# Splitting the shared SBUF scratch pool into a narrow and a wide pool, with the mLSTM value tiles re-laid out to fit

A Trainium2 kernel in Tile, reviewed for correctness before it was run.

## The reference

~~~python
import jax, jax.numpy as jnp
from jax import lax
import numpy as np
D_MODEL = 1024
BATCH = 1
SEQ = 1024
DEPTH = 2
MEM_LEN = 256
EPS = 1e-6
MIX_WIDTH = D_MODEL
ML_HEADS = 4
ML_WIDTH = MIX_WIDTH // 2
ML_HD = ML_WIDTH // ML_HEADS
ML_CHUNK = 64
RG_WIDTH = MIX_WIDTH - ML_WIDTH
RG_BLOCKS = 4
RG_BW = RG_WIDTH // RG_BLOCKS
RG_CONV = 4
RG_C = 8.0
IN_COLS = 4 * ML_WIDTH + 2 * ML_HEADS + 2 * RG_WIDTH
SW_HEADS = 16
SW_KV_HEADS = 4
SW_HD = D_MODEL // SW_HEADS
SW_GROUP = SW_HEADS // SW_KV_HEADS
SW_WINDOW = 128
SW_BLOCK = 128
QKV_COLS = (SW_HEADS + 2 * SW_KV_HEADS) * SW_HD
ROPE_THETA = 10000.0
X_HEADS = 4
X_HD = D_MODEL // X_HEADS
D_FF = 4 * D_MODEL
N_EVEN = (DEPTH + 1) // 2
N_ODD = DEPTH // 2
kernel_name = 'hybrid_mlstm_rglru_swa_sink_block'
def rms_norm(x, g):
    xf = x.astype(jnp.float32)
    y = xf * lax.rsqrt(jnp.mean(xf * xf, axis=-1, keepdims=True) + EPS)
    return (y * g.astype(jnp.float32)).astype(x.dtype)
def rotary(t, positions):
    d = t.shape[-1]
    half = d // 2
    inv = jnp.power(ROPE_THETA, -jnp.arange(half, dtype=jnp.float32) * 2.0 / d)
    ang = positions.astype(jnp.float32)[..., None] * inv
    cos = jnp.cos(ang)[:, :, None, :]
    sin = jnp.sin(ang)[:, :, None, :]
    t1 = t[..., :half].astype(jnp.float32)
    t2 = t[..., half:].astype(jnp.float32)
    return jnp.concatenate([t1 * cos - t2 * sin, t2 * cos + t1 * sin], axis=-1).astype(t.dtype)
def mlstm_chunkwise(q, k, v, i_pre, f_pre):
    B, S, H, dh = q.shape
    nc = S // ML_CHUNK
    f32 = jnp.float32
    def to_chunks(t):
        t = t.astype(f32).reshape((B, nc, ML_CHUNK) + t.shape[2:])
        return jnp.moveaxis(t, (1, 3), (0, 2))
    qc = to_chunks(q)
    kc = to_chunks(k) * (dh ** -0.5)
    vc = to_chunks(v)
    logi = to_chunks(i_pre)
    logf = to_chunks(jax.nn.log_sigmoid(f_pre.astype(f32)))
    causal = jnp.tril(jnp.ones((ML_CHUNK, ML_CHUNK), dtype=bool))
    def step(carry, inp):
        C, n, m = carry
        qb, kb, vb, li, lf = inp
        b = jnp.cumsum(lf, axis=-1)
        dmat = b[..., :, None] - b[..., None, :] + li[..., None, :]
        dmat = jnp.where(causal, dmat, -jnp.inf)
        m_t = jnp.maximum(b + m[..., None], jnp.max(dmat, axis=-1))
        decay_prev = jnp.exp(b + m[..., None] - m_t)
        s = jnp.einsum('bhtd,bhsd->bhts', qb, kb) * jnp.exp(dmat - m_t[..., None])
        num = jnp.einsum('bhts,bhsd->bhtd', s, vb) + decay_prev[..., None] * jnp.einsum('bhtd,bhde->bhte', qb, C)
        den = jnp.sum(s, axis=-1) + decay_prev * jnp.einsum('bhtd,bhd->bht', qb, n)
        h = num / jnp.maximum(jnp.abs(den), jnp.exp(-m_t))[..., None]
        b_last = b[..., -1]
        g = b_last[..., None] - b + li
        m_new = jnp.maximum(b_last + m, jnp.max(g, axis=-1))
        w_prev = jnp.exp(b_last + m - m_new)
        w_s = jnp.exp(g - m_new[..., None])
        C_new = w_prev[..., None, None] * C + jnp.einsum('bhs,bhsd,bhse->bhde', w_s, kb, vb)
        n_new = w_prev[..., None] * n + jnp.einsum('bhs,bhsd->bhd', w_s, kb)
        return (C_new, n_new, m_new), h
    init = (jnp.zeros((B, H, dh, dh), f32), jnp.zeros((B, H, dh), f32), jnp.zeros((B, H), f32))
    _, hs = lax.scan(step, init, (qc, kc, vc, logi, logf))
    hs = jnp.moveaxis(hs, (0, 2), (1, 3))
    return hs.reshape(B, S, H * dh)
def rg_lru_branch(rx, conv_w, conv_b, rg_wa, rg_ba, rg_wx, rg_bx, rg_lambda):
    B, S, _ = rx.shape
    xc = lax.conv_general_dilated(rx, conv_w[:, None, :], window_strides=(1,),
                                  padding=[(RG_CONV - 1, 0)],
                                  dimension_numbers=('NWC', 'WIO', 'NWC'),
                                  feature_group_count=RG_WIDTH) + conv_b
    xb = xc.reshape(B, S, RG_BLOCKS, RG_BW)
    r = jax.nn.sigmoid((jnp.einsum('bsnc,ncd->bsnd', xb, rg_wa).reshape(B, S, RG_WIDTH) + rg_ba).astype(jnp.float32))
    i = jax.nn.sigmoid((jnp.einsum('bsnc,ncd->bsnd', xb, rg_wx).reshape(B, S, RG_WIDTH) + rg_bx).astype(jnp.float32))
    log_a = -RG_C * r * jax.nn.softplus(-rg_lambda.astype(jnp.float32))
    a = jnp.exp(log_a)
    u = jnp.sqrt(-jnp.expm1(2.0 * log_a)) * (i * xc.astype(jnp.float32))
    def combine(e1, e2):
        a1, b1 = e1
        a2, b2 = e2
        return a1 * a2, a2 * b1 + b2
    _, h = lax.associative_scan(combine, (a, u), axis=1)
    return h
def mlstm_rglru_mixer(u, w_in, b_if, conv_w, conv_b, rg_wa, rg_ba, rg_wx, rg_bx, rg_lambda, w_out):
    B, S, _ = u.shape
    z = u @ w_in
    q, k, v, o, gif, rx, ry = jnp.split(z, [ML_WIDTH, 2 * ML_WIDTH, 3 * ML_WIDTH, 4 * ML_WIDTH,
                                            4 * ML_WIDTH + 2 * ML_HEADS,
                                            4 * ML_WIDTH + 2 * ML_HEADS + RG_WIDTH], axis=-1)
    gif = gif + b_if
    i_pre, f_pre = gif[..., :ML_HEADS], gif[..., ML_HEADS:]
    hm = mlstm_chunkwise(q.reshape(B, S, ML_HEADS, ML_HD), k.reshape(B, S, ML_HEADS, ML_HD),
                         v.reshape(B, S, ML_HEADS, ML_HD), i_pre, f_pre)
    y_a = jax.nn.sigmoid(o) * hm.astype(u.dtype)
    h_rg = rg_lru_branch(rx, conv_w, conv_b, rg_wa, rg_ba, rg_wx, rg_bx, rg_lambda)
    y_b = jax.nn.gelu(ry) * h_rg.astype(u.dtype)
    return jnp.concatenate([y_a, y_b], axis=-1) @ w_out
def sliding_window_sink_attention(u, positions, w_qkv, sinks, w_o):
    B, S, _ = u.shape
    qkv = u @ w_qkv
    q, k, v = jnp.split(qkv, [SW_HEADS * SW_HD, (SW_HEADS + SW_KV_HEADS) * SW_HD], axis=-1)
    q = rotary(q.reshape(B, S, SW_HEADS, SW_HD), positions).reshape(B, S, SW_KV_HEADS, SW_GROUP, SW_HD)
    k = rotary(k.reshape(B, S, SW_KV_HEADS, SW_HD), positions)
    v = v.reshape(B, S, SW_KV_HEADS, SW_HD)
    pad = ((0, 0), (SW_BLOCK, 0), (0, 0), (0, 0))
    kp = jnp.pad(k, pad)
    vp = jnp.pad(v, pad)
    nb = S // SW_BLOCK
    r = jnp.arange(SW_BLOCK)[:, None]
    c = jnp.arange(2 * SW_BLOCK)[None, :]
    diff = r + SW_BLOCK - c
    band = (diff >= 0) & (diff < SW_WINDOW)
    sink = sinks.astype(jnp.float32).reshape(SW_KV_HEADS, SW_GROUP)[None, :, :, None]
    scale = SW_HD ** -0.5
    def block(j):
        start = j * SW_BLOCK
        qb = lax.dynamic_slice_in_dim(q, start, SW_BLOCK, axis=1)
        kb = lax.dynamic_slice_in_dim(kp, start, 2 * SW_BLOCK, axis=1)
        vb = lax.dynamic_slice_in_dim(vp, start, 2 * SW_BLOCK, axis=1)
        s = jnp.einsum('blkgd,bckd->bkglc', qb, kb).astype(jnp.float32) * scale
        valid = band & (start + c - SW_BLOCK >= 0)
        s = jnp.where(valid, s, -jnp.inf)
        m = jnp.maximum(jnp.max(s, axis=-1), sink)
        p = jnp.exp(s - m[..., None])
        den = jnp.sum(p, axis=-1) + jnp.exp(sink - m)
        ob = jnp.einsum('bkglc,bckd->blkgd', p, vb.astype(jnp.float32))
        ob = ob / jnp.moveaxis(den, -1, 1)[..., None]
        return ob.astype(u.dtype)
    out = lax.map(block, jnp.arange(nb))
    out = jnp.moveaxis(out, 0, 1).reshape(B, S, SW_HEADS * SW_HD)
    return out @ w_o
def memory_cross_attention(u, mem, g_mem, w_q, w_kv, w_o):
    B, S, _ = u.shape
    M = mem.shape[1]
    q = (u @ w_q).reshape(B, S, X_HEADS, X_HD)
    kv = (rms_norm(mem, g_mem) @ w_kv).reshape(B, M, 2, X_HEADS, X_HD)
    k, v = kv[:, :, 0], kv[:, :, 1]
    s = jnp.einsum('bshd,bmhd->bhsm', q, k).astype(jnp.float32) * (X_HD ** -0.5)
    p = jax.nn.softmax(s, axis=-1)
    o = jnp.einsum('bhsm,bmhd->bshd', p.astype(v.dtype), v).reshape(B, S, D_MODEL)
    return o @ w_o
def squared_relu_mlp(u, w1, w2):
    return jnp.square(jax.nn.relu(u @ w1)) @ w2
def setup_inputs(seed: int = 0) -> dict:
    key = jax.random.key(seed)
    ks = iter(jax.random.split(key, 40))
    def nrm(shape, scale):
        return jax.random.normal(next(ks), shape, jnp.float32) * scale
    def gains(n):
        return 1.0 + nrm((n, D_MODEL), 0.02)
    x = nrm((BATCH, SEQ, D_MODEL), 1.0)
    mem = nrm((BATCH, MEM_LEN, D_MODEL), 1.0)
    positions = jnp.broadcast_to(jnp.arange(SEQ, dtype=jnp.int32)[None, :], (BATCH, SEQ))
    ev_w_in = nrm((N_EVEN, D_MODEL, IN_COLS), D_MODEL ** -0.5)
    ev_b_if = jnp.concatenate([nrm((N_EVEN, ML_HEADS), 0.1),
                               jnp.linspace(3.0, 6.0, ML_HEADS)[None, :] + nrm((N_EVEN, ML_HEADS), 0.01)], axis=-1)
    ev_conv_w = nrm((N_EVEN, RG_CONV, RG_WIDTH), RG_CONV ** -0.5)
    ev_conv_b = nrm((N_EVEN, RG_WIDTH), 0.01)
    ev_rg_wa = nrm((N_EVEN, RG_BLOCKS, RG_BW, RG_BW), RG_BW ** -0.5)
    ev_rg_ba = nrm((N_EVEN, RG_WIDTH), 0.01)
    ev_rg_wx = nrm((N_EVEN, RG_BLOCKS, RG_BW, RG_BW), RG_BW ** -0.5)
    ev_rg_bx = nrm((N_EVEN, RG_WIDTH), 0.01)
    a_c = jax.random.uniform(next(ks), (N_EVEN, RG_WIDTH), jnp.float32, 0.9, 0.999)
    a_base = a_c ** (1.0 / RG_C)
    ev_rg_lambda = jnp.log(a_base) - jnp.log1p(-a_base)
    ev_w_out = nrm((N_EVEN, MIX_WIDTH, D_MODEL), MIX_WIDTH ** -0.5)
    od_w_qkv = nrm((N_ODD, D_MODEL, QKV_COLS), D_MODEL ** -0.5)
    od_sinks = nrm((N_ODD, SW_HEADS), 1.0)
    od_w_o = nrm((N_ODD, SW_HEADS * SW_HD, D_MODEL), (SW_HEADS * SW_HD) ** -0.5)
    return {
        'x': x, 'mem': mem, 'positions': positions,
        'ev_w_in': ev_w_in, 'ev_b_if': ev_b_if, 'ev_conv_w': ev_conv_w, 'ev_conv_b': ev_conv_b,
        'ev_rg_wa': ev_rg_wa, 'ev_rg_ba': ev_rg_ba, 'ev_rg_wx': ev_rg_wx, 'ev_rg_bx': ev_rg_bx,
        'ev_rg_lambda': ev_rg_lambda, 'ev_w_out': ev_w_out,
        'od_w_qkv': od_w_qkv, 'od_sinks': od_sinks, 'od_w_o': od_w_o,
        'g_mix_pre': gains(DEPTH), 'g_mix_post': gains(DEPTH),
        'g_x_pre': gains(DEPTH), 'g_x_post': gains(DEPTH), 'g_mem': gains(DEPTH),
        'w_xq': nrm((DEPTH, D_MODEL, D_MODEL), D_MODEL ** -0.5),
        'w_xkv': nrm((DEPTH, D_MODEL, 2 * D_MODEL), D_MODEL ** -0.5),
        'w_xo': nrm((DEPTH, D_MODEL, D_MODEL), D_MODEL ** -0.5),
        'g_ff_pre': gains(DEPTH), 'g_ff_post': gains(DEPTH),
        'w_ff1': nrm((DEPTH, D_MODEL, D_FF), D_MODEL ** -0.5),
        'w_ff2': nrm((DEPTH, D_FF, D_MODEL), D_FF ** -0.5),
    }
def reference(x, mem, positions, ev_w_in, ev_b_if, ev_conv_w, ev_conv_b, ev_rg_wa, ev_rg_ba,
              ev_rg_wx, ev_rg_bx, ev_rg_lambda, ev_w_out, od_w_qkv, od_sinks, od_w_o,
              g_mix_pre, g_mix_post, g_x_pre, g_x_post, g_mem, w_xq, w_xkv, w_xo,
              g_ff_pre, g_ff_post, w_ff1, w_ff2):
    h = x
    for l in range(DEPTH):
        u = rms_norm(h, g_mix_pre[l])
        if l % 2 == 0:
            e = l // 2
            u = mlstm_rglru_mixer(u, ev_w_in[e], ev_b_if[e], ev_conv_w[e], ev_conv_b[e],
                                  ev_rg_wa[e], ev_rg_ba[e], ev_rg_wx[e], ev_rg_bx[e],
                                  ev_rg_lambda[e], ev_w_out[e])
        else:
            o = l // 2
            u = sliding_window_sink_attention(u, positions, od_w_qkv[o], od_sinks[o], od_w_o[o])
        h = h + rms_norm(u, g_mix_post[l])
        u = memory_cross_attention(rms_norm(h, g_x_pre[l]), mem, g_mem[l], w_xq[l], w_xkv[l], w_xo[l])
        h = h + rms_norm(u, g_x_post[l])
        u = squared_relu_mlp(rms_norm(h, g_ff_pre[l]), w_ff1[l], w_ff2[l])
        h = h + rms_norm(u, g_ff_post[l])
    return h
_drawn_inputs = setup_inputs
def setup_inputs(seed=0):
    import zlib
    import numpy as np
    out = dict(_drawn_inputs(seed))
    spreads = {}
    factors = {'ev_rg_ba': 30.377,
     'ev_rg_bx': 8.0,
     'od_sinks': 3.996,
     'g_mix_post': 3.372,
     'g_x_pre': 4.102,
     'g_x_post': 3.645,
     'g_ff_pre': 3.942,
     'g_ff_post': 4.115}
    for name, (base, spread) in spreads.items():
        noise = np.random.default_rng([zlib.crc32(name.encode()), seed]).standard_normal(out[name].shape)
        drawn = base * np.exp(spread * noise) if base else spread * noise
        out[name] = __import__('jax').numpy.asarray(drawn.astype(out[name].dtype))
    for name, factor in factors.items():
        out[name] = (out[name] * factor).astype(out[name].dtype)
    return out
~~~

## The kernel before

This version passed the check below.

Parts that the change does not touch are left out, as marked.

~~~python
import heapq
from contextlib import ExitStack
import numpy as np
import concourse.bass as bass
import concourse.tile as tile
from concourse import mybir
from concourse._compat import with_exitstack
F32 = mybir.dt.float32
F32R = mybir.dt.float32r
I32 = mybir.dt.int32
AF = mybir.ActivationFunctionType
ALU = mybir.AluOpType
AX = mybir.AxisListType
P = 128
D = 1024
S = 1024
EPS = 1e-6
NEG = -1.0e30
TPH = 4
HALF = 512
NWR = 3
NW = 5
NU = 4
NX = 35
NH = 4
XW = 520
NG = 3
NT = 5
RATIO = (0.0, 0.0)
UD, MD = 14.0, 13.0
SD, SG = 14.5, 9.5
TD, TG = 6.0, 3.5
XD, XG = 14.0, 6.0
WP = (0, 0, 0, 0)
C1, C2, C3, C4 = 3.5, 3.0, 4.5, 2.0
CP = 2
MID = (2, 2)
AHEAD = 0
FINE = 1
EARLY = (2, 2, 2)
ATT_ENG = (1, 1, 1)
K1D, K2D = 2.5, 5.0
RC, RE = 5.0, 2.0
E1, E2, E3, E4 = 8.5, 0.0, 0.0, 1.0
N1 = 6.0
Q1, Q2, Q3 = 4.0, 8.0, 6.0
B1, B2, B3 = 4.0, 4.0, 1.5
A1, A2, A3 = 1.5, 6.0, 6.0
GS = 5.5
RG, RS, RS0 = 6.5, 14.0, 8.0
D1, D2, D3, D4 = 7.0, 3.0, 5.5, 15.5
@with_exitstack
def trunk(ctx: ExitStack, tc, a, out, stop=99):
    nc = tc.nc
    act = nc.scalar.activation
    vec = nc.vector
    pool = nc.gpsimd
    last_of = {}
    def ordered(key, ins):
        if key in last_of:
            tc.add_manual_dep(
                ins.ins,
                last_of[key],
                mybir.DependencyInfo(mybir.DependencyClass.NoSync, mybir.DependencyReason.DATA),
                reason="order",
            )
        last_of[key] = ins.ins.name
        return ins
    in_order = [True]
    def mm(*ar, **kw):
        ins = nc.tensor.matmul(*ar, **kw)
        return ordered("pe", ins) if in_order[0] else ins
    def transpose(**kw):
        ins = nc.tensor.transpose(**kw)
        return ordered("pe", ins) if in_order[0] else ins
    cp = ctx.enter_context(tc.tile_pool(name="cp", bufs=1))
    sm = ctx.enter_context(tc.tile_pool(name="sm", bufs=1))
    wp = ctx.enter_context(tc.tile_pool(name="wp", bufs=1))
    up = ctx.enter_context(tc.tile_pool(name="up", bufs=NU))
    hp_ = ctx.enter_context(tc.tile_pool(name="hp", bufs=NH))
    xp = ctx.enter_context(tc.tile_pool(name="xp", bufs=NX))
    pg = ctx.enter_context(tc.tile_pool(name="pg", bufs=NG, space=bass.MemoryType.PSUM))
    pt = ctx.enter_context(tc.tile_pool(name="pt", bufs=NT, space=bass.MemoryType.PSUM))
    dp = ctx.enter_context(tc.tile_pool(name="dp", bufs=1, space=bass.MemoryType.DRAM))
    ctr = [0]
    def nm(s):
        ctr[0] += 1
        return f"{s}{ctr[0]}"
    clock = [0.0]
    pend = []
    busy = [False]
    credit = [0.0]
    ratio = [0.0]
    def defer(d, fn):
        ctr[0] += 1
        heapq.heappush(pend, (clock[0] + d, ctr[0], fn))
    def due():
        if busy[0]:
            return
        busy[0] = True
        while pend and pend[0][0] <= clock[0]:
            heapq.heappop(pend)[2]()
        busy[0] = False
    todo, loaded, parts = [], [], []
    la = [1]
    def load_ahead(n):
        while todo and len(loaded) < n:
            loaded.append(todo.pop(0))
            loaded[-1][0]()
    def fill(begin=True):
        while True:
            if begin and len(parts) < 2 + 1 and (todo or loaded):
                load_ahead(1)
# ... lines 114 to 121 left out
            else:
                return False
            clock[0] += c
            due()
            return True
    def pe(us):
        clock[0] += us
        if busy[0]:
            return
        due()
        credit[0] += us * ratio[0]
        while credit[0] > 0:
            c0 = clock[0]
            if not fill():
                break
            credit[0] -= clock[0] - c0
    def in_steps(gen, n, d):
        def step():
            for _ in range(n):
                if next(gen, step) is step:
                    return
            defer(d, step)
        step()
    def drain(use=True):
        while pend:
            if use and pend[0][0] > clock[0] and fill():
                continue
            clock[0] = max(clock[0], pend[0][0])
            due()
        while fill(False):
            pass
    def X(shape=(P, HALF), dt=F32, n="x"):
        assert int(np.prod(shape[1:])) <= XW
        return xp.tile(list(shape), dt, tag="x", name=nm(n))
    def H(n="h"):
        return hp_.tile([P, D], F32, tag="h", name=nm(n))
    def U(shape=(P, 8, HALF), n="u"):
        return up.tile(list(shape), F32R, tag="u", name=nm(n))
    def G(n="g"):
        return pg.tile([P, HALF], F32, tag="g", name=nm(n))
    def T(n="t"):
        return pt.tile([P, HALF], F32, tag="t", name=nm(n))
    def small(w, n="s", bufs=4):
        return sm.tile([P, w], F32, tag=f"sm{w}_{bufs}", name=nm(n), bufs=bufs)
    def f(ap):
        return ap.bitcast(F32)
    def split(h, l, src, eng=None):
        act(out=h, in_=src, func=AF.Copy)
        (eng or vec).tensor_tensor(out=l, in0=src, in1=f(h), op=ALU.subtract)
    def table(**kw):
        return ordered("table", act(**kw))
    def bc(ap, shape):
        return ap.to_broadcast(shape)
    def load_h(src, i):
        h = H("h")
        nc.sync.dma_start(out=h, in_=src[i * P : (i + 1) * P, :])
        return h
    cst = cp.tile([P, 288], F32, name="cst")
    nc.sync.dma_start(out=cst, in_=a["consts"][:, 0:288])
    ident = cst[:, 0:128]
# ... lines 182 to 190 left out
    def columns(rows, n):
        ps = T()
        transpose(out=ps[:, 0:n], in_=rows[0:n], identity=ident[0:n, 0:n])
        t = cp.tile([P, n], F32, name=nm("col"))
# ... lines 195 to 211 left out
    def gain(ap, in_w=False):
        g = wp.tile([P, D], F32, tag="wr", name=nm("gain"), bufs=NWR) if in_w else H("gain")
# ... lines 214 to 217 left out
    def normalise(h, ss, where):
        if where == "x":
            un = [X(n="un"), X(n="un")]
        else:
            un = h if where == "h" else H("un")
            un = [un[:, 0:HALF], un[:, HALF:D]]
        r = rsqrt(ss, "rs")
        act(out=un[0], in_=h[:, 0:HALF], func=AF.Copy, scale=r)
        vec.tensor_scalar(out=un[1], in0=h[:, HALF:D], scalar1=r, scalar2=None, op0=ALU.mult)
        return un
    def transposed(un, dsts):
        for n in range(2):
            ps = T("tr")
            for k in range(4):
                transpose(out=ps[:, k * P : (k + 1) * P], in_=un[n][:, k * P : (k + 1) * P], identity=ident)
            for g, uh, ul in dsts:
                t = X((P, 4, P), F32, "ut")
# ... lines 235 to 238 left out
                act(out=uh[:, q], in_=t, func=AF.Copy)
                pool.tensor_tensor(out=ul[:, q], in0=t, in1=f(uh[:, q]), op=ALU.subtract)
        pe(0.9)
    left = {}
    def pre_norm(h, g, u, t, delay, where=None):
# ... lines 244 to 247 left out
        def norm():
            un = normalise(h, ss, where)
            defer(delay, lambda: rest(un))
        def rest(un):
            transposed(un, [(g, u[0][:, :, c], u[1][:, :, c])])
            left[id(u)] -= 1
        defer(N1, norm)
# ... lines 255 to 278 left out
    def load_raw(src, shape):
        raw = wp.tile([P, *shape], F32, tag="wr", name=nm("wr"), bufs=NWR)
        srcs = src if isinstance(src, list) else [src]
        n = P // len(srcs)
        for i, q in enumerate(srcs):
            ordered("w", nc.sync.dma_start(out=raw[i * n : (i + 1) * n], in_=q))
        return raw
    def load_w(src, shape, raw=None):
        raw = load_raw(src, shape) if raw is None else raw
        w = wp.tile([P, 2, *shape], F32R, tag="w", name=nm("w"), bufs=NW)
        wcount[0] += 1
# ... lines 290 to 300 left out
    def mm3(ps, lh, ll, rh, rl, start, stop):
        mm(ps, lhsT=lh, rhs=rh, start=start, stop=False)
        mm(ps, lhsT=lh, rhs=rl, start=False, stop=False)
        mm(ps, lhsT=ll, rhs=rh, start=False, stop=stop)
    def proj_T(w, u, n=HALF, ps=None):
        ps = G() if ps is None else ps
# ... lines 307 to 310 left out
    def proj_tok(ws, u, t, ps=None):
        ps = G() if ps is None else ps
        k, K = 0, sum(w.shape[2] for w in ws)
        for w in ws:
            for j in range(w.shape[2]):
                c = slice(t * P, (t + 1) * P)
                mm3(ps, u[0][:, k, c], u[1][:, k, c], w[:, 0, j], w[:, 1, j], k == 0, k == K - 1)
                k += 1
                tick(k, K, 0.65 * ws[0].shape[3] / HALF)
        return ps
    def w_out(W, q, n, paired):
# ... lines 322 to 326 left out
        return [v[q // 2, e, :, i] for e in range(2)]
    def out_proj(W, y, g, hsrc, hdst, half, after=None, lhs=None, paired=False, early=()):
        ya = []
        g = gain(g)
        sy = small(16, "sy", 1)
        for n in range(2):
            ws = list(early) if n == 0 else []
            ws += [load_w(w_out(W, q, n, paired), (2, HALF)) for q in range(len(ws), 4)]
            pss = [None] * TPH
# ... lines 336 to 340 left out
            for t in range(TPH):
# ... lines 342 to 347 left out
                if n == 0:
                    yg, ss = X(n="y0"), sy[:, 2 * t : 2 * t + 2]
                    act(out=yg, in_=ps, func=AF.Copy)
                    post_half(yg, yg, g, ss, 0, pool)
                    ya.append((yg, ss))
                else:
                    yg, ss = X(n="y1"), ya[t][1]
# ... lines 355 to 359 left out
    def proj_lhs(ws, lhs, ks=None, ps=None):
        ps = G() if ps is None else ps
        K = len(lhs)
        for k in range(K) if ks is None else ks:
            j = ws[0].shape[2]
            w = ws[k // j]
            mm3(ps, lhs[k][0], lhs[k][1], w[:, 0, k % j], w[:, 1, k % j], k == 0, k == K - 1)
# ... lines 367 to 369 left out
    hd = [dp.tile([S, D], F32, name=f"h{i}") for i in range(5)] + [out[0]]
    memv = dp.tile([2, D, D], F32, name="memv")
    kvd = dp.tile([2, 2 * D, 256], F32, name="kvd")
# ... lines 373 to 383 left out
    def memory_rows():
        gcol.append(columns(gmem, 16))
        for n in range(2):
            for mt in range(2):
# ... lines 388 to 392 left out
    def memory_scale():
        rxs = []
        for mt in range(2):
# ... lines 396 to 398 left out
            r = rsqrt(ss, "rs")
            rx = X((P, P), F32, "rx")
            vec.tensor_copy(rx, r.broadcast_to([P, P]))
            rxs.append(rx)
        return rxs
    def memory_rbc(rxs):
# ... lines 405 to 408 left out
        vec.tensor_copy(rb, ps[:, 0:256])
        rbc.append(rb)
    def memory_kv(l, c):
        ps = G()
# ... lines 413 to 416 left out
        def out():
            t = X((P, 2, 256), F32, "kv")
            vec.tensor_tensor(
                out=t, in0=ps.rearrange("p (c m) -> p c m", c=2), in1=rbc[0][:, None, :].broadcast_to([P, 2, 256]), op=ALU.mult
# ... lines 421 to 428 left out
    memory_T(1, pool)
    kv_out.append(memory_kv(0, 2))
    mask_prev = cp.tile([P, P], F32, name="mask_prev")
    nc.sync.dma_start(out=mask_prev, in_=a["consts"][:, 288:416])
    mask_prevT = cp.tile([P, P], F32, name="mask_prevT")
    nc.sync.dma_start(out=mask_prevT, in_=a["consts"][:, 416:544])
    neg = cp.tile([P, 1], F32, name="neg")
    pool.memset(neg, NEG)
    ones4 = cp.tile([4, P], F32, name="ones4")
    pool.memset(ones4, 1.0)
    onez = cp.tile([P, 2], F32, name="onez")
# ... lines 440 to 453 left out
    b_if = cp.tile([4, 2], F32, name="b_if")
    nc.sync.dma_start(out=b_if[:, 0:1], in_=a["ev_b_if"][0, 0:4].rearrange("(p o) -> p o", o=1))
    nc.sync.dma_start(out=b_if[:, 1:2], in_=a["ev_b_if"][0, 4:8].rearrange("(p o) -> p o", o=1))
    sinkb = cp.tile([P, 16], F32, name="sinkb")
# ... lines 458 to 467 left out
    for fn in kv_out:
        fn()
    gcol.append(columns(grow, 48))
    vcol = columns(vrow, 32)
    for c in (4, 6, 8):
        memory_kv(0, c)()
    lam = vcol[:, 28:32]
    le, lp = cp.tile([P, 4], F32, name="le"), cp.tile([P, 4], F32, name="lp")
# ... lines 476 to 479 left out
    cs = cp.tile([P, 4], F32, name="cs")
# ... lines 481 to 483 left out
    cs2 = cp.tile([P, 4], F32, name="cs2")
# ... lines 485 to 490 left out
    def memory_products(l):
        W_o = a["w_xo"][l]
        kv = {}
        def v_group(h, n):
            st = {}
            def load():
                if n == 0:
                    kv[h] = kv_head(l, D + h * 256)
                st["raw"] = load_raw(w_rows(W_o, 2 * h, 2, n * HALF, HALF), (2, HALF))
            def start():
                w = st["w"] = wp.tile([P, 2, 2, HALF], F32R, tag="w", name=nm("w"), bufs=NW)
                split(w[:, 0], w[:, 1], st["raw"])
                return 0.0
            def part(mt):
                w, vT = st["w"], kv[h]
                ps = G()
                m = slice(mt * P, (mt + 1) * P)
# ... lines 508 to 516 left out
    def cross(l, half, u, hsrc, hdst, after, mid):
# ... lines 518 to 520 left out
        def scores(h, q, kT, i):
            ps = T("sc")
            p3 = ps.rearrange("p (t m) -> p t m", t=2)
            for j in range(2):
                c = slice((2 * i + j) * P, (2 * i + j + 1) * P)
                for k in range(2):
                    mm3(p3[:, j], q[k][0][:, c], q[k][1][:, c], kT[0][:, k], kT[1][:, k], k == 0, k == 1)
            st = small(8, "cx")
            mx, nmx, den, rc = st[:, 0:2], st[:, 2:4], st[:, 4:6], st[:, 6:8]
            vec.tensor_reduce(out=mx, in_=p3, op=ALU.max, axis=AX.X)
            vec.tensor_scalar(out=nmx, in0=mx, scalar1=-1.0 / 16.0, scalar2=None, op0=ALU.mult)
            p = X((P, 2, 256), F32, "p")
            for j in range(2):
                act(out=p[:, j], in_=p3[:, j], func=AF.Exp, scale=1.0 / 16.0, bias=nmx[:, j : j + 1], accum_out=den[:, j : j + 1])
            def norm():
                vec.reciprocal(out=rc, in_=den)
# ... lines 537 to 539 left out
            def stage():
                pT = T("ptr")
                for j in range(2):
                    for k in range(2):
                        transpose(out=pT[:, (2 * j + k) * P : (2 * j + k + 1) * P], in_=p[:, j, k * P : (k + 1) * P], identity=ident)
                ph, pl = X(dt=F32R, n="pTh"), X(dt=F32R, n="pTl")
                split(ph, pl, pT)
                for j in range(2):
# ... lines 548 to 554 left out
        for h in range(4):
# ... lines 556 to 559 left out
            for c in range(2):
                ps = proj_T(load_w(w_cols(W_q, h * 256 + c * P), (8, P)), u)
                qh, ql = X(dt=F32R, n="qh"), X(dt=F32R, n="ql")
                split(qh, ql, ps)
                q.append((qh, ql))
                pe(0)
            for i in range(2):
                defer(C1 + C4 * i, lambda h=h, q=q, kT=kT, i=i: scores(h, q, kT, i))
        out_proj(memv[l], None, a["g_x_post"][l], hsrc, hdst, half, after, lhs)
    def mlp(l, u, hsrc, hdst, after):
        W1, W2 = a["w_ff1"][l], a["w_ff2"][l]
        acc = [[None, None] for _ in range(8)]
        wpool[0] = 0
        g = None
        for c in range(8):
            hid = [[None, None] for _ in range(4)]
            ng = 4 if c == 0 else 2
            for n0 in range(0, 4, ng):
                ws = [load_w(w_cols(W1, (4 * c + n0 + j) * P), (8, P)) for j in range(ng)]
                for half in range(2):
                    if c == 0:
                        ready(u[half])
                    for j in range(ng):
                        ps = proj_T(ws[j], u[half])
                        r = H(n="rl")[:, 0:HALF]
                        act(out=r, in_=ps, func=AF.Relu)
                        vec.tensor_tensor(out=r, in0=ps, in1=r, op=ALU.mult)
                        hh, hl = X(dt=F32R, n="hh"), X(dt=F32R, n="hl")
                        split(hh, hl, r)
                        hid[n0 + j][half] = (hh, hl)
                        pe(0)
            def w2(n):
                return [load_w(w_rows(W2, 4 * c + 2 * q, 2, n * HALF, HALF), (2, HALF)) for q in range(2)]
            def tile_out(t, n, ws):
                lhs = []
                for k in range(4):
                    hh, hl = hid[k][t // 4]
                    s = slice((t % 4) * P, (t % 4 + 1) * P)
                    lhs.append((hh[:, s], hl[:, s]))
                ps = proj_lhs(ws, lhs)
                if c == 0:
                    acc[t][n] = X(n="acc")
                    act(out=acc[t][n], in_=ps, func=AF.Copy)
                else:
                    vec.tensor_tensor(out=acc[t][n], in0=ps, in1=acc[t][n], op=ALU.add)
                pe(0)
            if c < 7:
                for n in range(2):
                    ws = w2(n)
                    for t in range(8):
                        tile_out(t, n, ws)
            else:
                g = gain(a["g_ff_post"][l], True)
                wn = [w2(0), w2(1)]
                sy = small(16, "sy", 1)
                order = [(t, n) for t in range(8) for n in range(2)]
                if after is not None:
                    order[8:] = [(t, n) for n in range(2) for t in range(4, 8)]
                for t, n in order:
                    ss = sy[:, 2 * t : 2 * t + 2]
                    tile_out(t, n, wn[n])
                    post_half(acc[t][n], acc[t][n], g, ss, n, pool)
                    if n == 1:
                        h = post_norm(acc[t], ss, hsrc, hdst, t)
                        if after is not None:
                            after(t, h)
    W_in = a["ev_w_in"][0]
    rxc = cp.tile([P, 4, 3], F32, name="rxc")
    pool.memset(rxc, 0.0)
    hc = cp.tile([P, 4], F32, name="hc")
    pool.memset(hc, 0.0)
    mcar = cp.tile([4, 1], F32, name="mcar")
# ... lines 632 to 646 left out
    def gates(half, u, wg):
        gs = {}
        ps = G()
        for k in range(8):
            for i in range(2):
                mm(ps[0:100], lhsT=wg[k // 4][:, k % 4], rhs=u[i][:, k], start=k + i == 0, stop=k + i == 8)
        clock[0] += 3.5
        xi, xf, e, q = row("xi"), row("xf"), row("e"), row("q")
# ... lines 655 to 665 left out
        def decay():
            vec.scalar_tensor_tensor(out=q, in0=xf, scalar=0.0, in1=q, op0=ALU.min, op1=ALU.subtract)
            b, rk, am = e, X((P, HALF), F32, "rk"), row("am")
            pool.memset(rk, 0.0)
            av = rk[0:4]
            for c in range(4):
                vec.tensor_tensor_scan(
                    out=c3(b)[:, c], data0=c3(q)[:, c], data1=c3(q)[:, c], initial=0.0, op0=ALU.add, op1=ALU.bypass
                )
            vec.tensor_tensor(out=av, in0=xi, in1=b, op=ALU.subtract)
            for c in range(4):
                vec.tensor_tensor_scan(
# ... lines 678 to 680 left out
        def chain(b, rk, av, am):
# ... lines 682 to 689 left out
            M = am
# ... lines 691 to 695 left out
        def exps(sq, b, rk, av, M, mp, mpb):
            Mlast = c3(M)[:, :, P - 1 : P]
            pool.tensor_tensor(out=c3(xi), in0=c3(av), in1=Mlast.broadcast_to([4, 4, P]), op=ALU.subtract)
            table(out=rk[32:36], in_=xi, func=AF.Exp)
            pool.tensor_tensor(out=xf, in0=b, in1=M, op=ALU.add)
            table(out=rk[64:68], in_=xf, func=AF.Exp, scale=-1.0)
            pool.tensor_tensor(out=c3(q), in0=mpb, in1=c3(M), op=ALU.subtract)
            table(out=rk[96:100], in_=q, func=AF.Exp)
            wpv, wpd = sq[:, 16:20], sq[:, 32:48]
            vec.tensor_tensor(out=wpv, in0=mp[:, 0:4], in1=c3(M)[:, :, P - 1], op=ALU.subtract)
            table(out=wpv, in_=wpv, func=AF.Exp)
            vec.tensor_tensor(
                out=wpd.rearrange("p (h c) -> p h c", h=4),
                in0=wpv[:, None, :].broadcast_to([4, 4, 4]),
                in1=ident[0:4, 0:4, None].broadcast_to([4, 4, 4]),
                op=ALU.mult,
            )
            defer(3 * GS, lambda: gates_out(gs, wpd, rk))
        defer(GS, poly)
        return gs
    def gates_out(gs, wpd, rk):
        ps = T()
        mm(ps[:, 0:16], lhsT=ones4, rhs=wpd, start=True, stop=True)
        wpb = small(16, "wpb", 2)
        vec.tensor_copy(wpb, ps[:, 0:16])
        ps = T()
        for c in range(4):
            transpose(out=ps[:, c * P : (c + 1) * P], in_=rk[:, c * P : (c + 1) * P], identity=ident)
        gt = X((P, 4, P), F32, "gt")
        vec.tensor_copy(gt, ps.rearrange("p (c t) -> p c t", t=P))
        gs["gt"], gs["wpb"] = gt, wpb
        pe(0.6)
    def v_pair(u, hp):
        ws = [load_w(w_rows(W_in, 4 * q, 4, 1024 + hp * 256, 256), (4, 256)) for q in range(2)]
        vs = []
        for t in range(TPH):
            ps = G()
            proj_tok(ws, u, t, ps[:, 0:256])
            v = X((P, 2, 258), F32R, "v")
            p3 = ps[:, 0:256].rearrange("p (h d) -> p h d", h=2)
            act(out=v[:, :, 0:128], in_=p3, func=AF.Copy)
            vec.tensor_copy(v[:, :, 128:130], onez[:, None, :].broadcast_to([P, 2, 2]))
            vec.tensor_tensor(out=v[:, :, 130:258], in0=p3, in1=f(v[:, :, 0:128]), op=ALU.subtract)
            vs.append(v)
            pe(0)
        return vs
    def mlstm(half, u, h, vs, gs, yh, yl):
        vi = h % 2
        ch = [slice(c * P, (c + 1) * P) for c in range(4)]
        sc = 128.0 ** -0.5
        def stage1(st):
            gt, wpb, Mh, Ml = (gs[k] for k in ("gt", "wpb", "Mh", "Ml"))
            ps = T()
            mm(ps, lhsT=nsel[:, h], rhs=Mh, start=True, stop=False)
            mm(ps, lhsT=nsel[:, h], rhs=Ml, start=False, stop=True)
            dm = X(n="dm")
            vec.tensor_tensor(
                out=dm.rearrange("p (c t) -> p c t", t=P),
                in0=ps.rearrange("p (c t) -> p c t", t=P),
                in1=mask_ml[:, None, :].broadcast_to([P, 4, P]),
                op=ALU.add,
            )
            ps = T()
            for c in range(4):
                transpose(out=ps[:, ch[c]], in_=k32[:, ch[c]], identity=ident)
            wk = X(n="wk")
            vec.tensor_tensor(
                out=wk.rearrange("p (c t) -> p c t", t=P),
                in0=ps.rearrange("p (c t) -> p c t", t=P),
                in1=gt[:, :, 32 + h : 33 + h].broadcast_to([P, 4, P]),
                op=ALU.mult,
            )
            ps = T()
            for c in range(4):
                mm3(ps[:, ch[c]], kh[:, ch[c]], kl[:, ch[c]], qh[:, ch[c]], ql[:, ch[c]], True, True)
            defer(E1, lambda: weights(st, dm, wk, ps))
            pe(1.6)
        def weights(st, dm, wk, ps):
            gt = gs["gt"]
            for c in range(4):
                table(out=dm[:, ch[c]], in_=dm[:, ch[c]], func=AF.Exp, bias=gt[:, c, h : h + 1])
            wkh, wkl = X(dt=F32R, n="wkh"), X(dt=F32R, n="wkl")
            split(wkh, wkl, wk)
            st.update(wkh=wkh, wkl=wkl)
            defer(E2, lambda: scores(st, dm, ps))
        def scores(st, dm, ps):
            vec.tensor_tensor(out=dm, in0=ps, in1=dm, op=ALU.mult)
            defer(D2, lambda: stage2(st))
            defer(E3, lambda: scores_out(st, dm))
        def scores_out(st, dm):
            Ph, Pl = X(dt=F32R, n="Ph"), X(dt=F32R, n="Pl")
            split(Ph, Pl, dm)
            st.update(Ph=Ph, Pl=Pl)
        def stage2(st):
            wkh, wkl, wpb = st["wkh"], st["wkl"], gs["wpb"]
            Ca = X((P, 4, 130), F32, "Ca")
            vec.tensor_copy(Ca[:, 0], Cst[:, h])
            os = []
            for c in range(4):
                if c % 2 == 0:
                    ps = T()
                o = ps[:, (c % 2) * 130 : (c % 2 + 1) * 130]
                v = vs[c][:, vi]
                mm(o, lhsT=wkh[:, ch[c]], rhs=v[:, 0:130], start=True, stop=False)
                mm(o, lhsT=wkl[:, ch[c]], rhs=v[:, 0:130], start=False, stop=False)
                mm(o[:, 0:128], lhsT=wkh[:, ch[c]], rhs=v[:, 130:258], start=False, stop=True)
                os.append(o)
            for c in range(4):
                dst = Ca[:, c + 1] if c < 3 else Cst[:, h]
                vec.scalar_tensor_tensor(
                    out=dst, in0=Ca[:, c], scalar=wpb[:, h * 4 + c : h * 4 + c + 1], in1=os[c], op0=ALU.mult, op1=ALU.add
                )
            defer(E4, lambda: states(st, Ca))
            pe(1.3)
        def states(st, Ca):
            Ch, Cl = X((P, 4, 130), F32R, "Ch"), X((P, 4, 130), F32R, "Cl")
            split(Ch, Cl, Ca)
            st.update(Ch=Ch, Cl=Cl)
            defer(D3, lambda: stage3(st))
        def stage3(st):
            gt = gs["gt"]
            Ch, Cl, Ph, Pl = (st[k] for k in ("Ch", "Cl", "Ph", "Pl"))
            xx = X((P, 4, 130), F32, "xx")
            zero = half == 0
            oa, ob = [], []
            for c in range(4):
                if c % 2 == 0:
                    pb = T()
                ob.append(pb[:, (c % 2) * 130 : (c % 2 + 1) * 130])
                if c or not zero:
                    mm3(ob[c], qh[:, ch[c]], ql[:, ch[c]], Ch[:, c], Cl[:, c], True, True)
            for c in range(4):
                if c % 2 == 0:
                    pa = T()
                o = pa[:, (c % 2) * 130 : (c % 2 + 1) * 130]
                v = vs[c][:, vi]
                mm(o, lhsT=Ph[:, ch[c]], rhs=v[:, 0:130], start=True, stop=False)
                mm(o, lhsT=Pl[:, ch[c]], rhs=v[:, 0:130], start=False, stop=False)
                mm(o[:, 0:128], lhsT=Ph[:, ch[c]], rhs=v[:, 130:258], start=False, stop=True)
                oa.append(o)
            for c in range(4):
                if c == 0 and zero:
                    act(out=xx[:, c], in_=oa[c], func=AF.Copy)
                    continue
                act(out=xx[:, c], in_=ob[c], func=AF.Copy, scale=gt[:, c, 96 + h : 97 + h])
                vec.tensor_tensor(out=xx[:, c], in0=oa[c], in1=xx[:, c], op=ALU.add)
            dn = small(8, "dn")
            vec.scalar_tensor_tensor(out=dn[:, 0:4], in0=xx[:, :, 128], scalar=-1.0, in1=xx[:, :, 128], op0=ALU.mult, op1=ALU.max)
            vec.tensor_tensor(out=dn[:, 0:4], in0=dn[:, 0:4], in1=gt[:, :, 64 + h], op=ALU.max)
            vec.tensor_scalar(out=dn[:, 0:4], in0=dn[:, 0:4], scalar1=2.0, scalar2=None, op0=ALU.mult)
            vec.reciprocal(out=dn[:, 4:8], in_=dn[:, 0:4])
            hh = X(n="hh")
            vec.tensor_tensor(
                out=hh.rearrange("p (c t) -> p c t", t=P),
                in0=xx[:, :, 0:128],
                in1=dn[:, 4:8, None].broadcast_to([P, 4, P]),
                op=ALU.mult,
            )
            defer(D4, lambda: stage4(hh))
            pe(2.6)
        def stage4(hh):
            ps = T()
            for c in range(4):
                transpose(out=ps[:, ch[c]], in_=hh[:, ch[c]], identity=ident)
            vec.scalar_tensor_tensor(out=so, in0=so, scalar=1.0, in1=ps, op0=ALU.add, op1=ALU.mult)
            split(yh[:, h], yl[:, h], so, pool)
            pe(0.45)
        ps = proj_T(load_w(w_cols(W_in, h * P), (8, P)), u)
        qh, ql = X(dt=F32R, n="qh"), X(dt=F32R, n="ql")
        split(qh, ql, ps)
        pe(0)
        ps = proj_T(load_w(w_cols(W_in, 512 + h * P), (8, P)), u)
        k32 = X(n="k32")
        act(out=k32, in_=ps, func=AF.Copy, scale=sc)
        kh, kl = X(dt=F32R, n="kh"), X(dt=F32R, n="kl")
        split(kh, kl, k32, pool)
        pe(0)
# ... lines 873 to 878 left out
    def rglru(u, n, rg):
        gel = []
        ps = proj_T(load_w(w_cols(W_in, 2056 + n * P), (8, P)), u)
        rx = X((P, HALF + 3), F32, "rx")
        vec.tensor_copy(rx[:, 0:3], rxc[:, n])
        act(out=rx[:, 3 : HALF + 3], in_=ps, func=AF.Copy)
        vec.tensor_copy(rxc[:, n], rx[:, HALF : HALF + 3])
        xc = X(n="xc")
        vec.tensor_scalar(
            out=xc, in0=rx[:, 3 : HALF + 3], scalar1=vcol[:, 12 + n : 13 + n], scalar2=vcol[:, 16 + n : 17 + n], op0=ALU.mult, op1=ALU.add
        )
        for j in (2, 1, 0):
            vec.scalar_tensor_tensor(
                out=xc, in0=rx[:, j : j + HALF], scalar=vcol[:, 4 * j + n : 4 * j + n + 1], in1=xc, op0=ALU.mult, op1=ALU.add
            )
        wgr, wgh = X((P, 2, P), F32, "wgr"), X((P, 2, 2, P), F32R, "wgh")
# ... lines 895 to 897 left out
        def conv():
            xh, xl = X(dt=F32R, n="xch"), X(dt=F32R, n="xcl")
            split(xh, xl, xc)
            defer(RG, lambda: stage(xh, xl))
        def stage(xh, xl):
            r, ig, aa = X(n="r"), X(n="ig"), X(n="th")
            for i, dst in ((0, r), (1, ig)):
                ps = T()
                mm3(ps, wgh[:, 0, i], wgh[:, 1, i], xh, xl, True, True)
                table(out=dst, in_=ps, func=AF.Sigmoid, bias=vcol[:, 20 + 4 * i + n : 21 + 4 * i + n])
            pool.tensor_tensor(out=ig, in0=ig, in1=xc, op=ALU.mult)
# ... lines 909 to 919 left out
        def gelu():
            table(out=g, in_=g, func=AF.Sigmoid, scale=2.0 * (2.0 / np.pi) ** 0.5)
            pool.tensor_tensor(out=g, in0=g2, in1=g, op=ALU.mult)
        gel.append(g)
        defer(RE, gelu)
        pe(0)
# ... lines 926 to 941 left out
    def mixer0(half, u, wg, hdst, before_out):
# ... lines 943 to 945 left out
        for n in range(4):
            rglru(u, n, rg)
        vs = v_pair(u, 0)
        rglru_scan(rg, yh, yl)
        gs["exps"]()
        mlstm(half, u, 0, vs, gs, yh, yl)
        mlstm(half, u, 1, vs, gs, yh, yl)
        vs = v_pair(u, 1)
        mlstm(half, u, 2, vs, gs, yh, yl)
        mlstm(half, u, 3, vs, gs, yh, yl)
        before_out()
        load_ahead(AHEAD)
        def out(n):
            early = [load_w(w_out(a["ev_w_out"][0], q, 0, False), (2, HALF)) for q in range(n)]
            drain()
            out_proj(a["ev_w_out"][0], (yh, yl), a["g_mix_post"][0], hx, hdst, half, early=early)
# ... lines 962 to 964 left out
    def rope_tables():
        def t256(n):
            return X((P, 256), F32, n)
        r, pc, t, m, fr = t256("r"), t256("pc"), t256("tt"), t256("mm"), t256("fr")
        yield pool.tensor_tensor(
            out=r.rearrange("p (t j) -> p t j", t=8),
# ... lines 971 to 980 left out
        cs = X((P, 2, 8, 32), F32, "cos_sin")
        cos_sin.append(cs)
        first = True
        for s in (20, 10, 0):
            turns = (2.0 ** s / (2.0 * np.pi)) % 1.0
            hi = round(turns * 4096.0) / 4096.0
            lo = turns - hi
            yield from rnd(pc, r, s)
            yield pool.tensor_tensor(out=r, in0=r, in1=pc, op=ALU.subtract)
            yield pool.tensor_scalar(out=t, in0=pc, scalar1=hi / 2.0 ** s, scalar2=None, op0=ALU.mult)
            yield from rnd(m, t, 0)
            yield pool.tensor_tensor(out=t, in0=t, in1=m, op=ALU.subtract)
            if first:
                pool.tensor_copy(fr, t)
# ... lines 995 to 997 left out
            yield pool.tensor_tensor(out=fr, in0=fr, in1=t, op=ALU.add)
            first = False
        pool.tensor_scalar(out=t, in0=r, scalar1=1.0 / (2.0 * np.pi), scalar2=None, op0=ALU.mult)
        pool.tensor_tensor(out=fr, in0=fr, in1=t, op=ALU.add)
        us = []
        two_pi = 6.2831850
        for dst, off in ((cs[:, 1], 0.0), (cs[:, 0], 0.25)):
            u = t256("u")
            yield adds(u, fr, off)
            yield from rnd(m, u, 0)
            yield pool.tensor_tensor(out=u, in0=u, in1=m, op=ALU.subtract)
            us.append((dst, u))
        yield
        for dst, u in us:
            act(out=dst.rearrange("p t j -> p (t j)"), in_=u, func=AF.Sin, scale=two_pi)
    def rope(ps, nh, t, n):
# ... lines 1014 to 1026 left out
        r4 = r.rearrange("p h (e j) -> p h e j", e=2)
        for e, op in ((0, ALU.subtract), (1, ALU.add)):
            pool.tensor_tensor(out=r4[:, :, e], in0=r4[:, :, e], in1=q4[:, :, e], op=op)
        return r
    prev = {}
    ENG = [(vec, pool)[i] for i in ATT_ENG]
    def heads(t):
        return t.rearrange("p (g e d) -> p g e d", g=2, e=2)
    def mixer1(half, u, hsrc, hdst, before_out):
        K1 = [X(dt=F32R, n="K1") for _ in range(4)]
        K2 = [X(dt=F32R, n="K2") for _ in range(2)]
        V, dV = [], []
        last = dict(prev)
        ws = [load_w(w_rows(W_qkv, 2 * q, 2, 1024, HALF), (2, HALF)) for q in range(4)]
        for t in range(TPH):
            ps = proj_tok(ws, u, t)
            v = X((P, 2, 4, 64), F32R, "v")
            split(v[:, :, 0::3], v[:, :, 1:3], heads(ps[:, 256:512]))
            V.append(v)
            v32, dv = X((P, 256), F32, "v32"), None
            vec.tensor_copy(v32, ps[:, 256:512])
            if "v32" in prev:
                pv, dv = prev["v32"], X((P, 2, 4, 64), F32R, "dv")
                pool.tensor_tensor(out=pv, in0=pv, in1=v32, op=ALU.subtract)
                split(dv[:, :, 0::3], dv[:, :, 1:3], heads(pv))
            prev["v32"] = v32
            dV.append(dv)
            kr = rope(ps[:, 0:256], 4, half * TPH + t, "kr")
            def keys(t=t, kr=kr):
                sh, sl = X((P, 4, 2, 64), F32R, "ksh"), X((P, 4, 64), F32, "ksl")
                act(out=sh, in_=kr[:, :, None, :].broadcast_to([P, 4, 2, 64]), func=AF.Copy)
# ... lines 1058 to 1261 left out
_INS = [
# ... lines 1263 to 1279 left out
def build(inputs, stop=99):
# ... lines 1281 to 1283 left out
    for name, v in {**{n: inputs[n] for n in _INS}, **_constants()}.items():
        v = np.ascontiguousarray(v)
        arrays[f"in_{name}"] = v
        aps[name] = nc.dram_tensor(f"in_{name}", v.shape, mybir.dt.from_np(v.dtype), kind="ExternalInput").ap()
    o = nc.dram_tensor("out_0", (1, S, D), F32, kind="ExternalOutput").ap()
# ... lines 1289 to 1297 left out
~~~

## The change

The scratch pool had 35 slots of 520 floats, although only a few tiles need more than 512. The change keeps 35 slots but makes 26 of them 512 floats wide and 9 of them 520 wide, and a set of tile names chooses the pool. The value tile of the mLSTM, which was 516 floats, becomes a 260-float high part with the ones columns plus one 512-float tile holding the low parts of two token blocks. Nine of the sixteen MLP accumulators and several other short-lived tiles move to the wide pool to balance the load and save SBUF.

~~~diff
--- before.py
+++ after.py
@@ -20,11 +20,14 @@
 HALF = 512
 NWR = 3
 NW = 5
 NU = 4
-NX = 35
+NX = 26
+NXW = 9
 NH = 4
-XW = 520
+XW = 512
+XWW = 520
+WIDE = {"Cst", "Ca", "Ch", "Cl", "xx", "rx", "accw", "un", "y0", "y1", "rq", "kr", "v32", "kv"}
 NG = 3
 NT = 5
 RATIO = (0.0, 0.0)
 UD, MD = 14.0, 13.0
@@ -78,8 +81,9 @@
     wp = ctx.enter_context(tc.tile_pool(name="wp", bufs=1))
     up = ctx.enter_context(tc.tile_pool(name="up", bufs=NU))
     hp_ = ctx.enter_context(tc.tile_pool(name="hp", bufs=NH))
     xp = ctx.enter_context(tc.tile_pool(name="xp", bufs=NX))
+    xwp = ctx.enter_context(tc.tile_pool(name="xwp", bufs=NXW))
     pg = ctx.enter_context(tc.tile_pool(name="pg", bufs=NG, space=bass.MemoryType.PSUM))
     pt = ctx.enter_context(tc.tile_pool(name="pt", bufs=NT, space=bass.MemoryType.PSUM))
     dp = ctx.enter_context(tc.tile_pool(name="dp", bufs=1, space=bass.MemoryType.DRAM))
     ctr = [0]
@@ -150,8 +154,11 @@
             due()
         while fill(False):
             pass
     def X(shape=(P, HALF), dt=F32, n="x"):
+        if n in WIDE:
+            assert int(np.prod(shape[1:])) <= XWW
+            return xwp.tile(list(shape), dt, tag="xw", name=nm(n))
         assert int(np.prod(shape[1:])) <= XW
         return xp.tile(list(shape), dt, tag="x", name=nm(n))
     def H(n="h"):
         return hp_.tile([P, D], F32, tag="h", name=nm(n))
@@ -597,9 +604,9 @@
                     s = slice((t % 4) * P, (t % 4 + 1) * P)
                     lhs.append((hh[:, s], hl[:, s]))
                 ps = proj_lhs(ws, lhs)
                 if c == 0:
-                    acc[t][n] = X(n="acc")
+                    acc[t][n] = X(n="accw" if 2 * t + n < NXW else "acc")
                     act(out=acc[t][n], in_=ps, func=AF.Copy)
                 else:
                     vec.tensor_tensor(out=acc[t][n], in0=ps, in1=acc[t][n], op=ALU.add)
                 pe(0)
@@ -730,14 +737,16 @@
         vs = []
         for t in range(TPH):
             ps = G()
             proj_tok(ws, u, t, ps[:, 0:256])
-            v = X((P, 2, 258), F32R, "v")
+            v = X((P, 2, 130), F32R, "v")
+            if t % 2 == 0:
+                vl = X((P, 2, 2, 128), F32R, "vl")
             p3 = ps[:, 0:256].rearrange("p (h d) -> p h d", h=2)
             act(out=v[:, :, 0:128], in_=p3, func=AF.Copy)
             vec.tensor_copy(v[:, :, 128:130], onez[:, None, :].broadcast_to([P, 2, 2]))
-            vec.tensor_tensor(out=v[:, :, 130:258], in0=p3, in1=f(v[:, :, 0:128]), op=ALU.subtract)
-            vs.append(v)
+            vec.tensor_tensor(out=vl[:, t % 2], in0=p3, in1=f(v[:, :, 0:128]), op=ALU.subtract)
+            vs.append((v, vl[:, t % 2]))
             pe(0)
         return vs
     def mlstm(half, u, h, vs, gs, yh, yl):
         vi = h % 2
@@ -794,12 +803,12 @@
             for c in range(4):
                 if c % 2 == 0:
                     ps = T()
                 o = ps[:, (c % 2) * 130 : (c % 2 + 1) * 130]
-                v = vs[c][:, vi]
-                mm(o, lhsT=wkh[:, ch[c]], rhs=v[:, 0:130], start=True, stop=False)
-                mm(o, lhsT=wkl[:, ch[c]], rhs=v[:, 0:130], start=False, stop=False)
-                mm(o[:, 0:128], lhsT=wkh[:, ch[c]], rhs=v[:, 130:258], start=False, stop=True)
+                v, vl = vs[c][0][:, vi], vs[c][1][:, vi]
+                mm(o, lhsT=wkh[:, ch[c]], rhs=v, start=True, stop=False)
+                mm(o, lhsT=wkl[:, ch[c]], rhs=v, start=False, stop=False)
+                mm(o[:, 0:128], lhsT=wkh[:, ch[c]], rhs=vl, start=False, stop=True)
                 os.append(o)
             for c in range(4):
                 dst = Ca[:, c + 1] if c < 3 else Cst[:, h]
                 vec.scalar_tensor_tensor(
@@ -827,12 +836,12 @@
             for c in range(4):
                 if c % 2 == 0:
                     pa = T()
                 o = pa[:, (c % 2) * 130 : (c % 2 + 1) * 130]
-                v = vs[c][:, vi]
-                mm(o, lhsT=Ph[:, ch[c]], rhs=v[:, 0:130], start=True, stop=False)
-                mm(o, lhsT=Pl[:, ch[c]], rhs=v[:, 0:130], start=False, stop=False)
-                mm(o[:, 0:128], lhsT=Ph[:, ch[c]], rhs=v[:, 130:258], start=False, stop=True)
+                v, vl = vs[c][0][:, vi], vs[c][1][:, vi]
+                mm(o, lhsT=Ph[:, ch[c]], rhs=v, start=True, stop=False)
+                mm(o, lhsT=Pl[:, ch[c]], rhs=v, start=False, stop=False)
+                mm(o[:, 0:128], lhsT=Ph[:, ch[c]], rhs=vl, start=False, stop=True)
                 oa.append(o)
             for c in range(4):
                 if c == 0 and zero:
                     act(out=xx[:, c], in_=oa[c], func=AF.Copy)
~~~

## The check

The check is the build for the chip, then a run in the instruction-level simulator with its race detector on. The run must end, and the outputs must be finite and agree with the reference within bounds. The ways it can end:

A. it passes
B. a data race: two accesses to the same memory (SBUF, PSUM or DRAM) that nothing orders, a PSUM bank conflict among them
C. a semaphore race: a wait that different increments can meet, or an increment or clear that is not ordered with a wait and can change what the wait sees
D. deadlock or hang: instructions wait on each other for ever, whether the build finds the cycle, the simulator stops, or the run times out
E. NaN or inf turns up in an output or on the way
F. wrong values: finite, but they differ from the reference by more than the check allows
G. a read of memory that was never written or still holds another tile's data, or an access out of bounds
H. the build refuses the kernel: no space, an operand or instruction that the hardware rules do not allow, or a check of the builder such as low-precision accumulation
I. the chip stops the program with an error

## The review, before the run

**Space.** The pool was 35 × 2080 = 72800 B per partition and is now 26 × 2048 + 9 × 2080 = 71968 B. Nothing else grows, so running out of SBUF is not a concern.

**Shapes.** `Cst`, `Ca`, `Ch`, `Cl`, `xx` (520) and `rx` (515) are in `WIDE`. `v` is 2·130 = 260 and `vl` is 2·2·128 = 512. The visible `ut`, `gt`, `p`, `ksh` and mixer1 `v` are at most 512. A hidden request above 512 would hit the assert.

**Value layout.** `vl[:, t % 2]` is [P, 2, 128], and `vs[c][1][:, vi]` is [P, 128]. `v[:, vi]` is the same 130 columns as the old `v[:, 0:130]`. Both consumers, `stage2` and `stage3`, were converted. Each half of `vl` is written before it is read. The arithmetic is unchanged.

**PSUM.** Matmul order, flags and the two 130-column groups per bank are as before. The Trainium skill's PSUM page says a starting matmul clears the written-bits of its whole bank. Each group closes before the next opens, as in the passing version.

**Races.** All ordering is generated from tile accesses, and no manual edge changed.

**Slots.** This is the real risk. One elastic pool became two rigid ones, and idle wide slots can no longer serve narrow tiles. Slots are given in code order, so the build deadlocks if more tiles must be live at the same time at a first write than the tag has slots.

- MLP, narrow: 16 `hh`/`hl` plus 7 `acc` make 23 of 26. Wide: 2t+n < 9 gives exactly 9 `accw`, so all 9 are held. Any `kv` or `un` written before the last chunk's first `post_norm` would be stuck, but none is visible there.
- `out_proj`, wide: 4 `y0` and one `y1`, later traded for `un`, stays within about 8 or 9.
- Heads 0 to 3 of the mLSTM, narrow: two value sets are now 12 slots instead of 8. With `gt`, `Mh`, `Ml` and two heads in flight, the count is about 24 or 25. Wide is `Cst` plus about 3.
- `mixer0` at `v_pair(u, 0)`, narrow: this is the doubtful place. `gs["exps"]()` runs after `v_pair` and `rglru_scan`, and it still touches `xi`, `xf`, `e`, `q`, `am` and `rk`. `Mh` and `Ml` also exist by then. That is 8 slots if `row` allocates from `X`, and the other pools leave no room for it.
- In the same place, each finished `rglru` block must keep at least a decay tile, an input tile and `g`, so three blocks hold 9. If `r` must also survive until the scan, they hold 12.
- Block 3 is still in flight. With `RC` = 5 and `RG` = 6.5, its `stage` falls about 11.7 µs after its first projection. The first value tiles are written before that, so `v`, `vl` and a second `v` are already live (3).
- `stage` then holds `xc`, `wgh`, `xh`, `xl`, `r`, `ig`, `aa` and `g` (8). The sum is 8 + 9 + 8 + 3 = 28 or more against 26.
- At the end of `v_pair`, the value set's 6 slots give 8 + 12 + 6 = 26 at best, and 30 if `r` stays. The old pool held all this within 35. The new one leaves about seven wide slots idle here, because only `rx` and `Cst` are wide in this phase.
- Start of `mixer1`, wide: up to 8 deferred `un` tiles may still be live while `v32`, `kr` and `rq` are requested. That can reach 11 of 9 if that `pre_norm` uses `where == "x"`.

The hidden parts are `row`, the rest of `rglru`, and the `where` arguments. If rows do not come from `X`, or deferred work runs earlier, everything fits. The many names moved to `WIDE` suggest the author did some counting, but none of them relieves the RG-LRU phase.

The place that deserves least trust is the narrow pool between `rglru(u, 3, rg)` and `rglru_scan`, where `v_pair` now takes six slots.

Chances: A 38%, B 1%, C 1%, D 53%, E 1%, F 1%, G 1%, H 4%, I 0%.

Forecast: D

## The result

The version deadlocked.

~~~text
DeadlockException: Deadlock detected!
Tile gain636_3461 (needed by I-3462, InstDMACopy from kernel.py::221) is waiting for a slot of tag 'h' of pool 'hp' (bufs=4); all of that tag's slots are held by h480_2883, h511_2978, h540_3072, h555_3131.
Tile ig304_1958 (needed by I-1969, InstActivation from kernel.py::179) is waiting for a slot of tag 'x' of pool 'xp' (bufs=26); all of that tag's slots are held by Mh263_1748, Ml264_1749, ge213_1534, ge240_1646, ge268_1774, ge290_1876, ig232_1607, ig255_1715, ig280_1828, mch262_1741, nsel191_1423, q197_1447, r231_1606, r254_1714, r279_1827, r303_1957, rk246_1670, th233_1608, th256_1716, th281_1829, v298_1919, v301_1949, vl299_1920, xc275_1816, xf195_1445, xi194_1444.
Tile g324_2083 (needed by I-2084, InstMatmult from kernel.py::74) is waiting for a slot of tag 'g' of pool 'pg' (bufs=3); all of that tag's slots are held by g302_1953, g310_1998, g319_2049.
Tile w369_2315 (needed by I-2316, InstActivation from kernel.py::176) is waiting for a slot of tag 'w' of pool 'wp' (bufs=5); all of that tag's slots are held by w323_2080, w330_2124, w335_2156, w344_2201, w357_2270.
Tile wr424_2617 (needed by I-2618, InstDMACopy from kernel.py::291) is waiting for a slot of tag 'wr' of pool 'wp' (bufs=3); all of that tag's slots are held by wr368_2313, wr370_2318, wr411_2551.
If the tiles on a line above must be live at the same time, raise bufs= for their tag or give some of them another tag.
  line 1303, in kernel: nc, arrays = build(inputs)
  line 1298, in build: with tile.TileContext(nc) as tc:
~~~

## The repair

A later version passed the same check. Against the failing version:

~~~diff
--- before.py
+++ after.py
@@ -20,19 +20,22 @@
 HALF = 512
 NWR = 3
 NW = 5
 NU = 4
 NX = 26
 NXW = 9
 NH = 4
 XW = 512
 XWW = 520
-WIDE = {"Cst", "Ca", "Ch", "Cl", "xx", "rx", "accw", "un", "y0", "y1", "rq", "kr", "v32", "kv"}
+WIDE = {
+    "Cst", "Ca", "Ch", "Cl", "xx", "rx", "ig", "th", "dm", "so",
+    "accw", "un", "y0", "y1", "p", "qr", "rq", "kr", "v32", "kv", "ut",
+}
 NG = 3
 NT = 5
 RATIO = (0.0, 0.0)
 UD, MD = 14.0, 13.0
 SD, SG = 14.5, 9.5
 TD, TG = 6.0, 3.5
 XD, XG = 14.0, 6.0
 WP = (0, 0, 0, 0)
 C1, C2, C3, C4 = 3.5, 3.0, 4.5, 2.0
~~~

## Why

**Fault.** The change replaced one pool of 35 slots by `NX = 26` narrow and `NXW = 9` wide slots. It also cut the mLSTM value tile in two. In `v_pair`, the four tiles of a head pair became four `v` and two `vl`, all narrow. The RG-LRU phase just before it keeps many narrow tiles alive, and it got almost no relief: of its visible tiles only `rx` is in `WIDE`.

**Place.** Names carry a counter that rises in code order. The first waiter is `ig304`. It stands behind all 26 holders, of which `r303` is the latest.

The holder list has `v298`, `vl299` and `v301`. Trip t=0 makes a `v` and a `vl`, and t=1 makes only a `v`. `g302`, held in the `g` pool, follows as the accumulator of t=2. During that projection the deferred `stage` of the fourth RG-LRU block ran and asked for `r, ig, aa = X(n="r"), X(n="ig"), X(n="th")`. `r303` got the last slot. I-1969, an activation at line 179 (the `table` helper), is the first write of `ig304` and found none.

**Count of the 26.**
- Three finished blocks with `ge`, `r`, `ig`, `th` each: 12.
- The fourth block with `ge290`, `xc275`, `r303`: 3.
- The gates: `xi194`, `xf195`, `q197`, `rk246`, `mch262`, `Mh263`, `Ml264`: 7.
- `nsel191`: 1.
- The values: 3.

**Why none comes free.** `xc275` is read by `pool.tensor_tensor(out=ig, in0=ig, in1=xc, op=ALU.mult)`, which needs `ig304`. `xi`, `xf`, `q` and `rk` await the `table` calls of `exps`, which are chained behind I-1969 by `ordered("table", ...)`. The values, `Mh`, `Ml` and `nsel` are read by mLSTM matmuls that come later in the "pe" chain. The finished blocks' tiles appear to wait for `rglru_scan`, called after `v_pair`; its body is left out.

**Downstream lines.** The third `v` comes after `ig304` in the same tag, so `act(out=v[:, :, 0:128], in_=p3, func=AF.Copy)` cannot empty `g302`. `g310` and `g319` stay held too, and `g324`, later in code, waits. With the PE chain stopped, `w369`, `wr424` and `gain636`, each later still, wait as well. They are consequences.

By the same count the old pool would hold 25 of these tiles here (no `vl`) plus the now-wide ones, against 35; that version passed.

**Repair.** It adds `ig`, `th`, `dm`, `so`, `p`, `qr` and `ut` to `WIDE` and raises no count. `ig` and `th` bear on this message. Six holders leave the narrow pool, which then holds 20 at this moment, and `ig304` and the fourth `th` go wide as well. Four `ig`, four `th` and `Cst` come to 9 of 9 wide slots, so no other wide tile, the last `rx` included, can be live while all nine are. That is a cure by redistribution: the cycle is gone, and no check is bypassed.

None of `dm`, `so`, `p`, `qr` or `ut` is among the holders. Nothing in this message calls for them, though `dm` and `so` may relieve the mLSTM heads afterwards. Whether `ig` and `th` alone would pass was not run.

Not settled: `e` and `am` are absent from the list. Their last readers may have been reordered ahead of the stalled tables, but the hidden lines could say otherwise.

## On a chip

No program reaches a chip: the deadlock over slots is found while the kernel is built, at the exit of the `TileContext`, as the trace from `build` shows. The objection is not a formality, since the schedule cannot be completed with these slots. This rests on the tool message.

## The review in hindsight

The forecast was right, and the place was named: the narrow pool between `rglru(u, 3, rg)` and `rglru_scan`. The deciding step was to lay the deferred `stage` on the clock ("falls about 11.7 µs after its first projection") against the value tiles ("`v`, `vl` and a second `v` are already live (3)"). The tool shows exactly those three value tiles, and `g302` shows the third projection under way.

The sum "8 + 9 + 8 + 3 = 28 or more" reached the right side through errors that partly cancel. It counted `wgh`, `xh` and `xl` as held. Their last visible readers are the two `mm3` calls, which can finish before the second `table` writes `ig`, and none is in the list. It allowed three tiles per finished block and left `r` as an option, while four are held. It counted `e` and `am`, which are not listed, and missed `mch262` and `nsel191`. `nsel` is visible in `stage1` as `nsel[:, h]`, and its pool could have been asked about.

The remark that no name moved to `WIDE` relieves the RG-LRU phase is a little too strong: `rx` and `Cst`, which the review itself lists as wide there, do leave the narrow pool.

## What to carry to other kernels

When one pool of slots is split in two, recount each part at the busiest moment of every phase, because a slot idle in one part no longer serves the other. Count deferred work where it actually runs, which may be inside another routine's loop, and include tiles kept for a later consumer. Cutting one tile into several adds slots even when the bytes shrink. In a deadlock report with several waiters, look first at the earliest in code order; here the later ones followed from it.
